# Modulated block of recurrent and sparse-attention branches with normalised output projection

A Trainium2 kernel in Tile, and a series of changes to it. Each change is traced through the code, then its result is given.

The kernel streams `w_in` in steps of up to 1024 columns, splits each into `hi` and `lo` parts, and multiplies them with a split modulated input `U`, ten row blocks (`kb`) in turn. TensorE accumulates each group of a block in one or two `ps` banks, and `post` copies or adds them into the group's `acc` tile in SBUF. The modulation of each block comes from `w_ada` chunks, which are scaled by `c`, summed and added over partitions by a matmul with `ones`; some chunks of the first block go through matmuls with `c` instead. Recurrent, gated and attention branches run as Python generators that `run_bg` advances between and inside steps, with `used` and `live` counting the `slot` ring and the PSUM banks that `ps_x` takes. Tile orders all engines through the tiles they share, and a tile's slot is reused once its readers are done.

## The inputs

The reference program's inputs, by name, type and shape:

~~~text
x: float32 [1, 256, 4096]
c: float32 [1, 4096]
w_ada: float32 [1, 4096, 12288]
b_ada: float32 [1, 12288]
w_in: float32 [1, 4096, 11824]
rg_conv_w: float32 [1, 4, 1024]
rg_conv_b: float32 [1, 1024]
rg_w_a: float32 [1, 8, 128, 128]
rg_b_a: float32 [1, 1024]
rg_w_x: float32 [1, 8, 128, 128]
rg_b_x: float32 [1, 1024]
rg_lambda: float32 [1, 1024]
nsa_pe_k: float32 [1, 32, 128]
nsa_pe_v: float32 [1, 32, 128]
nsa_cmp_w1_k: float32 [1, 4096, 256]
nsa_cmp_w2_k: float32 [1, 256, 128]
nsa_cmp_w1_v: float32 [1, 4096, 256]
nsa_cmp_w2_v: float32 [1, 256, 128]
hg_lower_bounds: float32 [1, 1024]
hg_norm_g: float32 [1, 128]
w_out: float32 [1, 4096, 4096]
ln_g: float32 [1, 4096]
ln_b: float32 [1, 4096]
~~~

## The kernel

This version passes the check below. Parts that the changes do not touch are left out, as marked.

~~~python
import functools
import math
from contextlib import ExitStack
import numpy as np
import concourse.bass as bass
import concourse.tile as tile
from concourse import mybir
from concourse._compat import with_exitstack
FT = mybir.dt.float32
FR = mybir.dt.float32r
I32 = mybir.dt.int32
AF = mybir.ActivationFunctionType
OP = mybir.AluOpType
AX = mybir.AxisListType
P = 128
T = 256
DM = 4096
NKT = DM // P
HD = 128
N_CMP = 15
CMP_LEN = 32
SCALE = HD ** -0.5
SLOPES = [2.0 ** (-8.0 * h / 16) for h in range(1, 17)]
ALPHA = 2.0 ** 0.25
LN_EPS = 1e-5
RMS_EPS = 1e-6
BIG = 1e30
KB = [2, 2, 2, 3, 3] + [4] * 5
KB0 = [sum(KB[:i]) for i in range(len(KB))]
NKB = len(KB)
GROUPS = (
    [("kc", 0, 4096, 256, "nt"), ("vc", 0, 4352, 256, "nt")]
    + [("rg_g", i, 1024 + 256 * i, 256, "nt") for i in range(4)]
    + [("rg_x", i, 256 * i, 256, "nt") for i in range(4)]
    + [("hg_q", i, 7728 + 256 * i, 256, "nt") for i in range(4)]
    + [("hg_g", i, 10800 + 256 * i, 256, "nt") for i in range(4)]
    + [g for i in range(4) for g in (("hg_f", i, 8752 + 256 * i, 256, "nt"),
                                     ("hg_i", i, 9776 + 256 * i, 256, "tn"))]
    + [("ks", 0, 4608, 256, "nt"),
       ("nsa_q", 7, 2048 + 256 * 7, 256, "nt"), ("kw", 0, 5120, 256, "nt"), ("vw", 0, 5376, 304, "tn")]
    + [("nsa_g", i, 5680 + 256 * i, 256, "nt") for i in range(8)]
    + [("nsa_q", i, 2048 + 256 * i, 256, "nt") for i in range(7)]
    + [("vs", 0, 4864, 256, "tn")]
)
SILU = ("rg_g", "hg_q", "hg_g", "nsa_g")
def chunks(kb):
    n, out, cur, o = KB[kb], [], [], 0
    for g in GROUPS:
        m = max(1, min(n, 1024 // g[3]))
        for a in range(0, n, m):
            b = min(n, a + m)
            if o + (b - a) * g[3] > 1024:
                out.append((cur, o))
                cur, o = [], 0
            cur.append((g, a, b, o))
            o += (b - a) * g[3]
    out.append((cur, o))
    return out
def ada_blocks():
    out = []
    for kb, n in enumerate(KB):
        a, b = KB0[kb] * P, (KB0[kb] + n) * P
        out.append(([(DM + a, DM + b), (a, b)], max(1, 4 // n)))
    for i in range(8):
        out.append(([(2 * DM + 512 * i, 2 * DM + 512 * (i + 1))], 2))
    return [(r, sum(b - a for a, b in r), m) for r, m in out]
PARTS = [[0, 1, 2, 3, 12], [13, 14, 15, 4, 5], [6, 7, 8, 9, 10, 11]]
NB = 8
_PK = {}
_o = 0
for _n, _w in (("c", 32), ("conv_w", 32), ("conv_b", 8), ("b_a", 8), ("b_x", 8),
               ("lam", 8), ("lb", 8), ("g", 1), ("pe_k", 32), ("pe_v", 32), ("b_mod", 2 * NKT)):
    _PK[_n] = (_o, _o + _w)
    _o += _w
PACK_W = _o
PAD_W, SHIFT_W = 8, 48
TABLES = {AF.Sigmoid: "sigmoid", AF.Exp: "exp", AF.Sqrt: "sqrt"}
class Meter:
    def __init__(self, eng, fixed, rate):
        self.eng, self.fixed, self.rate, self.owed, self.given, self.table = eng, fixed, rate, 0.0, 0, None
    def __getattr__(self, name):
        f = getattr(self.eng, name)
        def call(*a, **k):
            o = k["out"] if "out" in k else a[0]
            table = TABLES.get(a[2]) if name == "activation" else None
            if table and table != self.table:
                self.table = table
                self.owed += 1.3
            self.given += 1
            self.owed += self.fixed + self.rate * math.prod(o.shape[1:])
            return f(*a, **k)
        return call
    def pass_time(self, us):
        self.owed = max(0.0, self.owed - us)
class Step:
    def __init__(self, kind, off, w, split=True):
        self.kind, self.off, self.w, self.split = kind, off, w, split
        self.work = []
        self.raw = self.hi = self.lo = None
@with_exitstack
def trunk(ctx: ExitStack, tc: tile.TileContext, pack, xT, xz, w_ada, b_row, w_in, w_out, rg_w, w1, w2,
# ... lines 102 to 108 left out
    consts = ctx.enter_context(tc.tile_pool(name="consts", bufs=1))
    strm = ctx.enter_context(tc.tile_pool(name="strm", bufs=1))
    ring = ctx.enter_context(tc.tile_pool(name="ring", bufs=1))
    psum = ctx.enter_context(tc.tile_pool(name="psum", bufs=1, space=bass.MemoryType.PSUM))
    NRING, NRAW, NSPL, NRA = 62, 4, 4, 4
    NPS = 5
    cnt = [0]
    live = [0]
    def nm(s):
        cnt[0] += 1
        return f"{s}_{cnt[0]}"
    used = [0]
    def drop(n=1):
        used[0] -= n
    def slot(name, shape, dt=FT):
        used[0] += 1
        return ring.tile(shape, dt, name=nm(name), tag="slot", bufs=NRING)
    def ps_mm():
        return psum.tile([P, 512], FT, name=nm("mm"), tag="ps", bufs=8)
    def ps_x():
        live[0] += 1
        assert live[0] <= NPS
        return psum.tile([P, 512], FT, name=nm("ps"), tag="ps", bufs=8)
    def ps_free(n=1):
        live[0] -= n
    def flat(arr, off, inner, parts=P):
        return bass.AP(tensor=arr.tensor, offset=arr.offset + off, ap=[[inner, parts], [1, inner]])
    pk = consts.tile([P, PACK_W], FT, name="pk")
    nc.sync.dma_start(pk, pack)
    def vec(n, i=None):
        a, b = _PK[n]
        return pk[:, a:b] if i is None else pk[:, a + i:a + i + 1]
    ones = consts.tile([P, P], FT, name="ones")
    dve.memset(ones, 1.0)
    ident = consts.tile([P, P], FT, name="ident")
    pool.memset(ident, 1.0)
    pool.affine_select(out=ident, in_=ident, pattern=[[-1, P]], compare_op=OP.is_equal, fill=0.0,
                            base=0, channel_multiplier=1)
    eps_ln = consts.tile([P, 1], FT, name="eps_ln")
    dve.memset(eps_ln, LN_EPS)
    eps_rms = consts.tile([P, 1], FT, name="eps_rms")
    dve.memset(eps_rms, RMS_EPS)
    consts.tile([P, PAD_W], FT, name="pad")
    ring.tile([P, SHIFT_W], FT, name="shift", tag="shift", bufs=1)
    late = {}
    def late_consts():
        dist = consts.tile([P, T], FT, name="dist")
        pool.iota(dist, pattern=[[-1, T]], base=P, channel_multiplier=1,
                       allow_small_or_imprecise_dtypes=True)
        yield 0
        pool.affine_select(out=dist, in_=dist, pattern=[[-1, T]], compare_op=OP.is_ge, fill=BIG,
                                base=P, channel_multiplier=1)
        yield 0
        late["dist"] = dist
        dc = consts.tile([P, 2, N_CMP], FT, name="dc")
        pool.iota(dc, pattern=[[P, 2], [-16, N_CMP]], base=-(CMP_LEN - 1), channel_multiplier=1,
                       allow_small_or_imprecise_dtypes=True)
        yield 0
        pool.affine_select(out=dc, in_=dc, pattern=[[P, 2], [-16, N_CMP]], compare_op=OP.is_ge,
                                fill=BIG, base=-(CMP_LEN - 1), channel_multiplier=1)
        yield 0
        cb = consts.tile([P, 16, 2, N_CMP], FT, name="cb")
        for h in range(16):
            dve.tensor_scalar(cb[:, h], dc, -SLOPES[h] / SCALE, None, op0=OP.mult)
            yield 0
        late["cb"] = cb
        vm = consts.tile([P, 1], FT, name="vm")
        pool.memset(vm, 1.0)
        yield 0
        pool.affine_select(out=vm, in_=vm, pattern=[[0, 1]], compare_op=OP.is_ge, fill=0.0,
                                base=-(CMP_LEN - 1), channel_multiplier=1)
        yield 0
        late["vm"] = vm
        masks = {}
        for L in (1, 2, 4, 8, 16, 32, 64):
            m = consts.tile([P, 64 // L, L], FT, name=f"mask{L}")
# ... lines 185 to 192 left out
            masks[L] = m
        late["masks"] = masks
        lam = vec("lam")
        tm = [consts.tile([P, 8], FT, name=f"sp{i}") for i in range(6)]
        ab, e, w, w2_, s, mx = tm
# ... lines 198 to 200 left out
        yield 0
        dve.tensor_scalar(w, e, 2.0, None, op0=OP.add)
        yield 0
        dve.reciprocal(w2_, w)
# ... lines 205 to 211 left out
        for kk in range(17, 0, -2):
            dve.tensor_mul(s, s, w2_)
            dve.tensor_scalar(s, s, 1.0 / kk, None, op0=OP.add)
            yield 0
        dve.tensor_mul(s, s, w)
        yield 0
        dve.tensor_scalar(mx, lam, -1.0, 0.0, op0=OP.mult, op1=OP.max)
        yield 0
        dve.scalar_tensor_tensor(s, s, 2.0, mx, op0=OP.mult, op1=OP.add)
        yield 0
        for n_, f_ in (("m8", -8.0), ("p4", 4.0)):
            late[n_] = consts.tile([P, 8], FT, name=n_)
            dve.tensor_scalar(late[n_], s, f_, None, op0=OP.mult)
            yield 0
        lb = vec("lb")
        lbm, lbe, lbs = (consts.tile([P, 8], FT, name=f"lb{i}") for i in range(3))
        dve.tensor_max(lbm, lb, lb)
# ... lines 229 to 238 left out
        yield 0
        dve.tensor_scalar(lbe, lbm, -1.0, 1.0, op0=OP.mult, op1=OP.add)
        yield 0
        late["lb"], late["lb1"] = lbm, lbe
    U = {}
    def load_x(kb):
        tiles = []
        for a in range(0, KB[kb], 2):
            n = min(2, KB[kb] - a)
            x_ = slot("xT", [P, n, T])
            k0 = KB0[kb] + a
            nc.sync.dma_start(x_, bass.AP(tensor=xT.tensor, offset=xT.offset + k0 * T,
                                          ap=[[NKT * T, P], [1, n * T]]))
            tiles.append((x_, n))
        return tiles
    def make_u(kb, xt, sc, sh):
        a = 0
        for x_, n in xt:
            for i in range(n):
                dve.tensor_scalar(x_[:, i], x_[:, i], sc[:, a + i:a + i + 1], sh[:, a + i:a + i + 1],
                                        op0=OP.mult, op1=OP.add)
            uh = slot("uh", [P, n, T], FR)
            ul = slot("ul", [P, n, T], FR)
            act.copy(uh, x_)
            dve.tensor_sub(ul, x_, uh)
            drop()
            for i in range(n):
                U[KB0[kb] + a + i] = (uh[:, i], ul[:, i])
            a += n
            yield 0
    ADA = ada_blocks()
    ada_off = np.cumsum([0] + [DM * w for _, w, _ in ADA]).tolist()
    ada_state = {}
    def ada_load(b, i, tag="ra"):
        _, w, m = ADA[b]
        raw = strm.tile([P, m, w], FT, name=nm(tag), tag=tag, bufs=NRA if tag == "ra" else NRAW)
        nc.sync.dma_start(raw.rearrange("p m w -> p (m w)"), flat(w_ada, ada_off[b] + i * m * P * w, m * w))
        return raw
    def ada_begin(b):
        _, w, m = ADA[b]
        ada_state[b] = [ps_x() for _ in range(0, w, 512)]
    pending = []
    cur, tick = [0], [0]
    n_cmp = [0]
    def ada_chunk(b, i, now, tag="ra"):
        while len(pending) + n_cmp[0] >= NRA:
            ada_sum()
        pending.append((now, b, i, ada_load(b, i, tag), cur[0]))
    def ada_sum():
        _, b, i, raw, _ = pending.pop(0)
        _, w, m = ADA[b]
        acc = ada_state[b]
        for j in range(m):
            c_ = vec("c", i * m + j)
            for q, ps in enumerate(acc):
                r_ = raw[:, j, q * 512:min(w, (q + 1) * 512)]
                n = r_.shape[-1]
                if i == 0 and j == 0:
                    dve.tensor_scalar(ps[:, :n], r_, c_, None, op0=OP.mult)
                else:
                    dve.scalar_tensor_tensor(ps[:, :n], r_, c_, ps[:, :n], op0=OP.mult, op1=OP.add)
        if b >= NKB and i == NKT // m - 1:
            fibers.append([gate_end(b - NKB), 1, 0, 0, tick[0] + GATE_WAIT])
    def ada_on_pe(raw, first):
        _, w, m = ADA[0]
        if first:
            ada_state["pe"] = ps_x()
        for j in range(m):
            for q in range(w // P):
                nc.tensor.matmul(ada_state["pe"][:, q:q + 1], lhsT=raw[0][:, j, q * P:(q + 1) * P],
                                 rhs=vec("c", raw[1] * m + j), start=first and j == 0 and q == 0,
                                 stop=False, skip_group_check=True)
    def ada_end(kb, xt=None):
        n = KB[kb]
        xt = xt or load_x(kb)
        while any(r_[1] == kb for r_ in pending):
            ada_sum()
        acc = []
        for q, ps in enumerate(ada_state.pop(kb)):
            m = min(512, 2 * n * P - 512 * q)
            t_ = strm.tile([P, 512], FT, name=nm("aacc"), tag="aacc", bufs=2)
            act.copy(t_[:, :m], ps[:, :m])
            ps_free()
            acc += [t_[:, o:o + P] for o in range(0, m, P)]
        yield 1
        pp = ada_state.pop("pe") if kb == 0 else ps_x()
        for q in range(2 * n):
            nc.tensor.matmul(pp[:, q:q + 1], lhsT=acc[q], rhs=ones[:, 0:1],
                             start=kb > 0, stop=True, skip_group_check=kb == 0)
        yield 0
        md = consts.tile([P, 8], FT, name=nm("md"), tag="md", bufs=2)
        dve.tensor_add(md[:, :2 * n], pp[:, :2 * n], vec("b_mod")[:, 2 * KB0[kb]:2 * KB0[kb] + 2 * n])
        ps_free()
        dve.tensor_scalar(md[:, :n], md[:, :n], 1.0, None, op0=OP.add)
        yield from make_u(kb, xt, md[:, :n], md[:, n:])
    gate1 = [None] * 8
    def gate_end(i):
        g_ = slot("gate", [P, 512])
        nc.sync.dma_start(g_, bass.AP(tensor=b_row.tensor, offset=b_row.offset + i * 512, ap=[[0, P], [1, 512]]))
        acc = strm.tile([P, 512], FT, name=nm("aacc"), tag="aacc", bufs=2)
        act.copy(acc, ada_state.pop(NKB + i)[0])
        ps_free()
        yield 1, PE_GAP
        pp = ps_x()
        nc.tensor.matmul(pp, lhsT=ones, rhs=acc, start=True, stop=True)
        yield 0
        dve.scalar_tensor_tensor(g_, pp, 1.0, g_, op0=OP.add, op1=OP.add)
        ps_free()
        gate1[i] = g_
        yield 0
    steps = []
    ACC = {}
    done = set()
    n_post = [0]
    gl = consts.tile([P, 2, 48], FT, name="gl")
    off = 0
    for kb in range(NKB):
        state = {}
        for items, width in chunks(kb):
# ... lines 358 to 361 left out
            for g, a, b, o in items:
                def mm(st=st, g=g, a=a, b=b, o=o, kb=kb, state=state):
                    name, i, _, w, lay = g
                    k0 = KB0[kb] + a
                    hi, lo = (t_[:, o:o + (b - a) * w].rearrange("p (k w) -> p k w", w=w) for t_ in (st.hi, st.lo))
                    if a == 0:
                        state[name, i] = [ps_mm() for _ in range(2 if w > 256 else 1)]
                    ps = state[name, i]
                    for j in range(2):
                        dst = ps[j][:, :w] if w > 256 else ps[0][:, j * 256:(j + 1) * 256]
                        for k in range(b - a):
                            uh, ul = U[k0 + k]
                            s, e = a + k == 0, a + k == KB[kb] - 1
                            if lay == "nt":
                                wh, wl = hi[:, k, j * P:(j + 1) * P], lo[:, k, j * P:(j + 1) * P]
                                seq = ((wh, uh), (wh, ul), (wl, uh))
# ... lines 378 to 381 left out
                            for n_, (l_, r_) in enumerate(seq):
                                nc.tensor.matmul(dst, lhsT=l_, rhs=r_, start=s and n_ == 0, stop=e and n_ == 2)
                        yield
                def post(g=g, b=b, kb=kb, state=state):
# ... lines 386 to 388 left out
                    key = (name, i)
                    ps = state.pop(key)
                    if kb == 0:
                        ACC[key] = slot("acc", [P, 2, 256])
                    acc = ACC[key]
                    if w > 256:
                        pairs = [(x_, ps[j][:, c0:c1]) for j in range(2)
                                 for x_, c0, c1 in ((acc[:, j], 0, 256), (gl[:, j], 256, 304))]
                    else:
                        pairs = [(acc.rearrange("p a b -> p (a b)"), ps[0])]
                    n_post[0] += 1
                    for x_, p_ in pairs:
                        if kb == 0:
                            act.copy(x_, p_)
                        elif w == 256 and n_post[0] % EVAC[KB[kb]] == EVAC[KB[kb]] - 1:
                            t_ = strm.tile([P, 512], FT, name=nm("ev"), tag="ev", bufs=2)
                            act.copy(t_, p_)
                            pool.tensor_add(x_, t_, x_)
                        else:
                            dve.tensor_add(x_, p_, x_)
                    if kb == NKB - 1:
                        if name in SILU:
                            t_ = strm.tile([P, 2, 256], FT, name=nm("ev"), tag="ev", bufs=2)
                            act.activation(t_, acc, AF.Sigmoid)
                            pool.tensor_mul(acc, acc, t_)
                        done.add(key)
                st.work.append((mm, post))
    n_win = len(steps)
# ... lines 417 to 419 left out
    CMP = {}
    def cmp_step(which, c):
        st = Step("cmp", (which * 8 + c) * P * 1024, 1024, split=False)
        st.which = which
        def mm():
            s_ = CMP[which]
            if c == 0:
                s_["ph"] = ps_x()
            for i in range(4):
                l = 4 * c + i
                for hf in range(2):
                    nc.tensor.matmul(s_["ph"][:, hf * 256:hf * 256 + 2 * N_CMP],
                                     lhsT=st.raw[:, i * 256 + hf * P:i * 256 + (hf + 1) * P],
                                     rhs=s_["kpe"][l // 16][:, l % 16].rearrange("p a b -> p (a b)"),
                                     start=(l == 0 and hf == 0), stop=(l == CMP_LEN - 1 and hf == 1),
                                     skip_group_check=True)
                if i == 1:
                    yield
            n_cmp[0] -= 1
            done.add(("cmp", which, c))
            yield
        def post():
            if c < 7:
                return
            s_ = CMP[which]
            h_ = consts.tile([P, 2, 2 * N_CMP], FT, name=f"cmp_h{which}")
            sg = strm.tile([P, 2, 256], FT, name=nm("ev"), tag="ev", bufs=2)
            ph = s_["ph"].rearrange("p (a b) -> p a b", a=2)[:, :, :2 * N_CMP]
            act.activation(sg[:, :, :2 * N_CMP], ph, AF.Sigmoid)
            dve.tensor_mul(h_, ph, sg[:, :, :2 * N_CMP])
            ps_free()
            drop(2)
            s_["h"] = h_
            done.add(("cmp_h", which))
        st.work.append((mm, post))
        return st
    def cmp_prep(which):
        src = ACC.pop(("vc" if which else "kc", 0))
        pe = vec("pe_v" if which else "pe_k")
        kv = src.rearrange("p g (j b) -> p b g j", b=16)
        kpe = []
        for a in range(2):
            t_ = slot("kpe", [P, 16, 2, N_CMP])
            for g in range(2):
                dve.tensor_add(t_[:, :, g], kv[:, :, g, a:a + N_CMP],
                               pe[:, 16 * a:16 * a + 16, None].to_broadcast([P, 16, N_CMP]))
                yield 0
            kpe.append(t_)
        CMP[which] = {"kpe": kpe}
        drop(1)
        yield 0
    def cmp_fin():
        w2s = slot("w2s", [P, 2, 2, P])
        nc.sync.dma_start(w2s.rearrange("p a b c -> p (a b c)"), flat(w2, 0, 512))
        kcT = consts.tile([P, 2 * N_CMP], FT, name="kcT")
        vcm = consts.tile([N_CMP, 2, P], FT, name="vcm")
        yield 1
        pk_ = ps_x()
        for hf in range(2):
            nc.tensor.matmul(pk_[:, :2 * N_CMP], lhsT=w2s[:, 0, hf], rhs=CMP[0]["h"][:, hf],
                             start=hf == 0, stop=hf == 1)
        for g in range(2):
            for hf in range(2):
                nc.tensor.matmul(pk_[:N_CMP, 128 + g * P:128 + (g + 1) * P],
                                 lhsT=CMP[1]["h"][:, hf, g * N_CMP:(g + 1) * N_CMP],
                                 rhs=w2s[:, 1, hf], start=hf == 0, stop=hf == 1)
        act.copy(kcT, pk_[:, :2 * N_CMP])
        act.copy(vcm, pk_[:N_CMP, 128:128 + 2 * P])
        ps_free()
        drop()
        late["kcT"], late["vcm"] = kcT, vcm
        act.activation(gl, gl, AF.Sigmoid)
        dve.tensor_scalar(gl[:, 0, 0:48:3], gl[:, 0, 0:48:3], late["vm"], None, op0=OP.mult)
        done.add("nsa_ready")
        yield 0
    YT = {}
    def finish_y(pair, y):
        yh = slot("yh", [P, 2, T], FR)
        yl = slot("yl", [P, 2, T], FR)
        act.copy(yh, y)
        yield 0
        pool.tensor_sub(yl, y, yh)
        drop()
        yield 0, PE_GAP
        YT[pair] = (yh, yl)
        yield 0
    def rg_fiber(p):
        ws = slot("rgw", [P, 2, 2, P])
        nc.sync.dma_start(ws.rearrange("p a j e -> p (a j e)"), flat(rg_w, p * P * 512, 512))
        x = ACC.pop(("rg_x", p))
        y = slot("rgy", [P, 2, T])
        for j in range(2):
            n = 2 * p + j
# ... lines 513 to 573 left out
    def hg_fiber(p):
# ... lines 575 to 598 left out
        A, B = (slot("hgA", [P, 4, P]) for _ in range(2))
# ... lines 600 to 605 left out
        L = 1
# ... lines 607 to 664 left out
        rs = consts.tile([P, 4], FT, name=nm("rs"), tag="rs", bufs=2)
# ... lines 666 to 679 left out
    def nsa_fiber(p):
# ... lines 681 to 686 left out
        sm = consts.tile([P, 32], FT, name=nm("sm"), tag="sm", bufs=LANES[2] + 1)
        lc = consts.tile(n4, FT, name=nm("lc"), tag="lc", bufs=LANES[2] + 1)
        E, e0s = [], []
        def scores(j):
            s1, s0 = ps_x(), ps_x()
            for b in range(2):
                nc.tensor.matmul(s1[:, b * T:(b + 1) * T], lhsT=q[:, j, P:], rhs=kk[b][:, g], start=True, stop=True)
                nc.tensor.matmul(s0[:, b * P:(b + 1) * P], lhsT=q[:, j, :P], rhs=kk[b][:, g, :P],
                                 start=True, stop=True)
            return s1, s0
# ... lines 697 to 713 left out
        def exps(j):
            e0, e1 = E[j]
            mx, su = sm[:, 8 + 8 * j:12 + 8 * j], sm[:, 12 + 8 * j:16 + 8 * j]
            for x, e in ((0, e0), (1, e1)):
                for b in range(2):
                    i = 2 * x + b
                    act.activation(e[:, b], e[:, b], AF.Exp, bias=mx[:, i:i + 1], scale=SCALE,
                                         accum_out=su[:, i:i + 1])
        def scales(j):
            h = 2 * p + j
            su = sm[:, 12 + 8 * j:16 + 8 * j]
            dve.reciprocal(su, su)
            dve.tensor_mul(su.rearrange("p (x b) -> p x b", x=2), su.rearrange("p (x b) -> p x b", x=2),
                                 gl[:, :, 3 * h + 1:3 * h + 3])
        def weights(j):
            su = sm[:, 12 + 8 * j:16 + 8 * j]
            for x, e in enumerate(E[j]):
                for b in range(2):
                    i = 2 * x + b
                    dve.tensor_scalar(e[:, b], e[:, b], su[:, i:i + 1], None, op0=OP.mult)
# ... lines 734 to 778 left out
        def turn(j, b):
            e0, e1 = E[j]
            pt = ps_x()
            nc.tensor.transpose(pt[:, 0:P], e0[:, b], ident)
            nc.tensor.transpose(pt[:, P:2 * P], e1[:, b, :P], ident)
            nc.tensor.transpose(pt[:, 2 * P:3 * P], e1[:, b, P:], ident)
            return pt
        def bring(pt):
            eT = slot("eT", [P, 3, P])
            act.copy(eT.rearrange("p a b -> p (a b)"), pt[:, :3 * P])
            ps_free()
            return eT
        def pv(po, j, b, eT):
            o = po[:, j * T:(j + 1) * T]
            v0, v1 = (vv[b][:, x, g * P:(g + 1) * P] for x in range(2))
            nc.tensor.matmul(o, lhsT=v0, rhs=eT[:, 0:2], start=b == 0, stop=False)
            nc.tensor.matmul(o[:, P:], lhsT=v1, rhs=eT[:, 2], start=False, stop=False)
            if b == 1:
                nc.tensor.matmul(o, lhsT=vcm[:, g], rhs=pcT[:N_CMP, j * T:(j + 1) * T], start=False, stop=True)
# ... lines 798 to 832 left out
    Z, XZ = {}, {}
    stats = consts.tile([P, 2, NB, 6], FT, name="stats")
    off_o = 0
    wout_steps = []
    LP = len(PARTS) - 1
    for pi, part in enumerate(PARTS):
        for nb in range(NB):
            state = {}
            for ci, pr in enumerate(part):
                st = Step("wout", off_o, 1024)
                off_o += P * 1024
                st.pr, st.part = pr, pi
                def mm(st=st, pi=pi, nb=nb, ci=ci, pr=pr, state=state, part=part):
                    if ci == 0 and pi == LP:
                        for x in range(2):
# ... lines 848 to 865 left out
                def post(x, pi=pi, nb=nb, ci=ci, state=state, part=part, between=None):
# ... lines 867 to 884 left out
                    elif (2 * nb + x) % Z_ACT == Z_ACT - 1:
                        t_ = strm.tile([P, 512], FT, name=nm("ev"), tag="ev", bufs=2)
# ... lines 887 to 906 left out
    N = len(order)
    src_of = {"win": w_in, "wout": w_out, "cmp": w1}
    def load(st):
        if st.kind == "cmp":
            while len(pending) + n_cmp[0] == NRA:
                ada_sum()
            n_cmp[0] += 1
            st.raw = strm.tile([P, 1024], FT, name=nm("ra"), tag="ra", bufs=NRA)
            nc.sync.dma_start(st.raw, flat(w1, st.off, 1024))
            return
        st.raw = strm.tile([P, st.w], FT, name=nm("raw"), tag="raw", bufs=NRAW)
        nc.sync.dma_start(st.raw, flat(src_of[st.kind], st.off, st.w))
    def split(st):
        if not st.split:
            return
        st.hi = strm.tile([P, st.w], FR, name=nm("hi"), tag="hi", bufs=NSPL)
        st.lo = strm.tile([P, st.w], FR, name=nm("lo"), tag="lo", bufs=NSPL)
        m = int(st.w * (1 - POOL_SHARE[st.i >= n_win0])) // 32 * 32
        if m <= 512 and live[0] < HP_PS:
            hp = ps_x()
            act.copy(st.hi, st.raw)
            act.copy(hp[:, :m].bitcast(FR), st.raw[:, :m])
            pool.tensor_sub(st.lo[:, m:], st.raw[:, m:], st.hi[:, m:])
            dve.tensor_sub(st.lo[:, :m], st.raw[:, :m], hp[:, :m])
            ps_free()
            return
        act.copy(st.hi, st.raw)
        pool.tensor_sub(st.lo[:, m:], st.raw[:, m:], st.hi[:, m:])
        dve.tensor_sub(st.lo[:, :m], st.raw[:, :m], st.hi[:, :m])
    n_win0 = last0
    at = {}
    def add_at(i, f):
        at.setdefault(i, []).append(f)
# ... lines 940 to 956 left out
    def when(x):
        return g0 + x * even + slow * min(1.0, max(0.0, (x - PAUSE[0]) / (PAUSE[1] - PAUSE[0])))
# ... lines 959 to 972 left out
    def ease(now):
        while pending and (pending[0][0] <= now - (TOL if pending[0][1] >= NKB else AGE)
                           or (dve.owed < SLACK and pending[0][4] <= now - SOON)):
            ada_sum()
    add_at(first_of[3] + 10, lambda: fibers.append([late_consts(), 0, 0, 0, 0]))
    GB = {}
    def load_gb(row, i):
        t_ = GB[row, i] = slot("gb", [P, 512])
        nc.sync.dma_start(t_, bass.AP(tensor=ln_gb.tensor, offset=ln_gb.offset + row * DM + i * 512,
                                      ap=[[0, P], [1, 512]]))
# ... lines 983 to 987 left out
    def load_rows():
        for j in range(NB // 2):
            rows.append(strm.tile([P, 1024], FT, name=nm("rows"), tag="ra", bufs=NRA))
            pool.memset(rows[j], 0.0)
            nc.sync.dma_start(rows[j][0:2], bass.AP(tensor=ln_gb.tensor, offset=ln_gb.offset + j * 1024,
                                                    ap=[[DM, 2], [1, 1024]]))
        for _ in range(2):
            rows.append(strm.tile([P, P], FT, name=nm("lw"), tag="ev", bufs=2))
            pool.memset(rows[-1], 0.0)
            pool.memset(rows[-1][0:2], 1.0)
# ... lines 998 to 1004 left out
    for which in range(2):
        waiting.append(([("vc", 0), ("cmp", 0, 4)] if which else [("kc", 0)], 0, 2, lambda which=which: cmp_prep(which), 3))
    waiting.append(([("cmp_h", 0), ("cmp_h", 1), ("vw", 0)], 0, 1, cmp_fin, 2))
    for p in range(8):
        waiting.append((["nsa_ready", ("nsa_q", p), ("nsa_g", p), ("ks", 0), ("kw", 0), ("vs", 0), ("vw", 0)],
                        1, 4, lambda p=p: nsa_fiber(p), 2))
    lanes = [[w_ for w_ in waiting if w_[4] == n] for n in range(4)]
    heavy = [[], [], [], []]
    def advance(rec):
        now = tick[0]
        if now < rec[4] or rec[1] > NPS - live[0]:
            return True
        try:
            u0, w0 = used[0], [e.given for e in engines]
            r_ = next(rec[0])
            rec[3] += used[0] - u0
            r_ = r_ if isinstance(r_, tuple) else (r_, 1)
            owed = max([e.owed for e, w_ in zip(engines, w0) if e.given > w_], default=0.0)
            rec[1], rec[4] = r_[0], now + max(1, math.ceil((owed + AFTER[r_[1] > 1]) / HALF))
            if len(r_) > 2:
                rec[2] = r_[2]
            return True
        except StopIteration:
            return False
    def lane_of(st):
        if st.kind == "cmp":
            return 3
        pr = st.pr
        return 0 if pr < 4 else 2 if pr < 12 else 1
    def lapse(us):
        for e in engines:
            e.pass_time(us)
    def run_bg(force=None):
        tick[0] += 1 if cur[0] >= n_win0 else 2
        fibers[:] = [r_ for r_ in fibers if advance(r_)]
        for n, (lane, busy) in enumerate(zip(lanes, heavy)):
            for r_ in list(busy):
                if n != force and max(dve.owed, act.owed) > MAY_OWE:
                    continue
                if not advance(r_):
                    busy.remove(r_)
            while len(busy) < LANES[n] and lane and tick[0] >= since[n] + STAGGER[n] and not (0 < n < 3 and lanes[n - 1]):
                need, first, cost, mk, _ = lane[0]
                if (all(x in done for x in need)
                        and used[0] + cost + sum(max(0, r_[2] - r_[3]) for h_ in heavy for r_ in h_) <= NRING - SPARE):
                    lane.pop(0)
                    since[n] = tick[0]
                    busy.append([mk(), first, cost, 0, 0])
                else:
                    break
    ada_begin(0)
    x0 = load_x(0)
    for i in range(NKT // ADA[0][2]):
        if i % ON_PE == ON_PE - 1:
            raw = ada_load(0, i)
            ada_on_pe((raw, i), i == ON_PE - 1)
        else:
            ada_chunk(0, i, 0, "raw")
            ada_sum()
    for _ in ada_end(0, x0):
        pass
    SA = NSPL - 1
    AHEAD = NRAW + SA
    for i in range(min(AHEAD, N)):
        load(order[i])
        if i < SA:
            split(order[i])
        for f in at.pop(i - LEAD, []):
            f()
    posts = []
    junk = consts.tile([P, 1], FT, name="junk")
    at_cmp[:] = pos[id(cs[0])] - 3, pos[id(cs[-1])]
    for i in range(N):
        st, cur[0] = order[i], i
        if i + SA < N:
            split(order[i + SA])
        if i + AHEAD < N and order[i + AHEAD].split:
            load(order[i + AHEAD])
        if i + CMP_AHEAD < N and not order[i + CMP_AHEAD].split:
            load(order[i + CMP_AHEAD])
        for f in at.pop(i, []):
            f()
        turns = 0
        while st.kind != "win" and not (
                st.which in CMP and live[0] < NPS if st.kind == "cmp" else st.pr in YT):
            n_ = sum(map(len, heavy))
            run_bg(lane_of(st))
            lapse(HALF)
            turns += 1
            if turns > 40:
                if pending:
                    ada_sum()
                ada_loads(i)
            if not n_ and not any(heavy) or turns > 3000:
                raise RuntimeError(f"stuck at {i}: {used} {live} {[list(map(len, x)) for x in (lanes, heavy)]} {len(fibers)} {len(pending)} {st.kind}")
        for mm, post in st.work:
            for h_, _ in enumerate(mm()):
                if h_ == 0:
                    if posts:
                        posts.pop(0)()
                    if i >= n_win0:
                        lapse(HALF)
                        run_bg()
            if st.kind == "wout":
                post(0)
                posts.append(functools.partial(post, 1))
            else:
                posts.append(post)
        if st.kind == "win" and (order[i + 1].kind == "wout" or
                                 (order[i + 1].kind == "win" and order[i + 1].kb != st.kb)):
            drop(2 * ((KB[st.kb] + 1) // 2))
        lapse(HALF if i >= n_win0 else HALF * st.w / 512)
        run_bg()
        ease(i)
        ada_loads(i)
    mv = consts.tile([P, 2, 2], FT, name="mv")
    nmean = consts.tile([P, 2], FT, name="nmean")
    def moments(x):
        dve.bn_aggr(mv[:, x], stats[:, x])
        act.activation(mv[:, x, 1:2], mv[:, x, 1:2], AF.Sqrt, bias=eps_ln)
    def prepare(x):
        dve.reciprocal(mv[:, x, 1:2], mv[:, x, 1:2])
        dve.scalar_tensor_tensor(nmean[:, x:x + 1], mv[:, x, 0:1], -1.0, mv[:, x, 1:2], op0=OP.mult, op1=OP.mult)
        pr = ps_x()
        nc.tensor.matmul(pr[0:1, :P], lhsT=nmean[:, x:x + 1], rhs=ident, start=True, stop=True)
        act.copy(rows[-1 - x][0:1], pr[0:1, :P])
        ps_free()
    def by_pool(x, i):
        z = Z[x, i]
        act.activation(z, z, AF.Identity, bias=nmean[:, x:x + 1], scale=mv[:, x, 1:2])
        pool.tensor_mul(z, z, GB[0, i])
        pool.tensor_add(z, z, GB[1, i])
        return out[x, i], z
    def by_rows(x, i):
        z, pb = Z[x, i], ps_x()
        nc.tensor.matmul(pb, lhsT=rows[-1 - x], rhs=rows[i // 2][:, i % 2 * 512:i % 2 * 512 + 512], start=True, stop=True)
        dve.scalar_tensor_tensor(z, z, mv[:, x, 1:2], pb, op0=OP.mult, op1=OP.add)
        ps_free()
        nc.sync.dma_start(out[x, i], z)
    act.activation(junk, eps_ln, AF.Sqrt)
    moments(0)
    posts.pop(0)(between=lambda: prepare(0))
    moments(1)
    for x in range(2):
        slow = [by_pool(x, i) for i in BY_POOL]
        todo = [i for i in range(NB) if i not in BY_POOL]
        for n, i in enumerate(todo):
            by_rows(x, i)
            if x == 0 and n == 1:
                prepare(1)
            if n % 3 == 2 and slow:
                nc.sync.dma_start(*slow.pop(0))
GB_AHEAD = 4
BY_POOL = (0, 4)
LEAD = 5
HP_PS = 4
RG_COST = 4
Z_ACT = 1
ON_PE = 5
AGE = 3
LANES = (2, 3, 3, 1)
STAGGER = (0, 0, 8, 0)
CMP_FROM = 5
CMP_AHEAD = 3
GATE_WAIT = 4
MAY_OWE = 2.5
PE_GAP = 2
RG_GAP = 2
HG_GAP = 1
GATE_FROM = 2
GATE_TO = 30
PAUSE = (0.1, 0.3, 0)
EARLY = (1, 8)
TOL = 8
SLACK = 0.8
SOON = 4
HALF = 1.28
AFTER = (0.2, 1.5)
EVAC = {1: 2, 2: 2, 3: 3, 4: 1000}
POOL_SHARE = (0.55, 0.5)
SPARE = 0
MARGIN = 5
END_AT = 6
def _layouts(i):
# ... lines 1189 to 1194 left out
    lay["pack"] = np.concatenate(
        [col(f("c")[0]), conv, col(f("rg_conv_b")[0]),
         col(f("rg_b_a")[0]), col(f("rg_b_x")[0]), col(f("rg_lambda")[0]), col(f("hg_lower_bounds")[0]),
         col(f("hg_norm_g")[0]), f("nsa_pe_k")[0].T, f("nsa_pe_v")[0].T]
        + [col(b_ada[a:b]) for r, _, _ in ada_blocks()[:NKB] for a, b in r], axis=1)
    lay["xT"] = x.T.reshape(NKT, P, T).transpose(1, 0, 2).reshape(P, NKT * T)
    lay["xz"] = x.reshape(2, P, NB, 512).transpose(2, 0, 1, 3).reshape(-1)
    w = f("w_ada")[0]
    parts = []
    for r, width, m in ada_blocks():
        sub = np.concatenate([w[:, a:b] for a, b in r], axis=1)
        parts.append(sub.reshape(NKT // m, m, P, width).transpose(0, 2, 1, 3).reshape(-1))
    rows = [b_ada[a:b] for r, _, _ in ada_blocks()[NKB:] for a, b in r]
    lay["w_ada"] = np.concatenate(parts)
    lay["b_row"] = np.concatenate(rows)
# ... lines 1210 to 1231 left out
def kernel(**inputs):
# ... lines 1233 to 1236 left out
    for name, a in _layouts(inputs).items():
        a = np.ascontiguousarray(a)
        arrays[f"in_{name}_dram"] = a
        args.append(nc.dram_tensor(f"in_{name}_dram", a.shape, mybir.dt.from_np(a.dtype), kind="ExternalInput").ap())
    args.append(nc.dram_tensor("out_0_dram", (2, NB, P, 512), FT, kind="ExternalOutput").ap())
# ... lines 1242 to 1247 left out
~~~

## The check

Each version is built for the chip and then run in the instruction-level simulator with its race detector on. The run must end, and the outputs must be finite and agree with the reference within bounds. A version can fail by a data race (a PSUM bank conflict among them), a semaphore race, a deadlock, NaN or inf, wrong values, a read of memory that it has not written, or a refusal by the build. The simulator fills memory that was never written with NaN and refuses most reads of bytes that still belong to an earlier tile. Tile gives a tile its slot at its first write; tiles of one tag take their slots in the order in which the code first writes them, while other ready work may be reordered; a deadlock over slots is found when the kernel is built.

## Change 1, to the kernel above

~~~diff
--- before.py
+++ after.py
@@ -1160,7 +1160,8 @@
 HP_PS = 4
 RG_COST = 4
 Z_ACT = 1
-ON_PE = 5
+ON_PE = 3
+N_IDLE = 8
 AGE = 3
 LANES = (2, 3, 3, 1)
 STAGGER = (0, 0, 8, 0)
~~~

The change lowers `ON_PE` from 5 to 3, so that more chunks of the first block go through `ada_on_pe`, and defines `N_IDLE`. Two things are to be checked: whether the sums in `ada_state["pe"]` stay intact from the one `start` matmul to those in `ada_end`, and whether the `ra` tiles of the `ada_on_pe` chunks can share four slots.

`ADA[0]` is 512 wide with `m` equal to 2, so the loop makes 16 trips, and `i % ON_PE == ON_PE - 1` now picks trips 2, 5, 8, 11 and 14. Trip 2 takes `ada_state["pe"]`, and its matmul at `j == 0`, `q == 0` is the only one with `start`. The Trainium skill's PSUM page states that such a matmul clears the written-bits of its bank over the quadrants it writes, here all four, and that a matmul without it overwrites where the bit is clear and adds where it is set. Columns 1 to 3 therefore begin with an overwrite. Everything later adds, and so do the four matmuls of `ada_end`, where `start=kb > 0` is false. Trip 0 still goes to `ada_chunk`, so the VectorE sum keeps its initial `tensor_scalar`.

The five picked chunks take `ra` tiles through `ada_load(0, i)`; the other eleven use `raw`. An `ra` tile is read only by the eight matmuls right after its load. The fifth tile needs one earlier tile's slot, and those matmuls wait for nothing that follows, so four slots serve.

Verdict: it passes the check.

Result: the version passed the check.

## Change 2, on top of change 1

~~~diff
--- before.py
+++ after.py
@@ -271,7 +271,7 @@
     ada_state = {}
     def ada_load(b, i, tag="ra"):
         _, w, m = ADA[b]
-        raw = strm.tile([P, m, w], FT, name=nm(tag), tag=tag, bufs=NRA if tag == "ra" else NRAW)
+        raw = strm.tile([P, m, w], FT, name=nm(tag), tag=tag, bufs=4)
         nc.sync.dma_start(raw.rearrange("p m w -> p (m w)"), flat(w_ada, ada_off[b] + i * m * P * w, m * w))
         return raw
     def ada_begin(b):
@@ -1054,21 +1054,29 @@
                     break
     ada_begin(0)
     x0 = load_x(0)
+    tags = [t_ for t_ in ("raw", "hi", "lo", "ra") for _ in range(4)]
     for i in range(NKT // ADA[0][2]):
         if i % ON_PE == ON_PE - 1:
-            raw = ada_load(0, i)
+            raw = ada_load(0, i, tags[i])
             ada_on_pe((raw, i), i == ON_PE - 1)
         else:
-            ada_chunk(0, i, 0, "raw")
+            ada_chunk(0, i, 0, tags[i])
             ada_sum()
-    for _ in ada_end(0, x0):
-        pass
+    end0 = ada_end(0, x0)
+    next(end0)
     SA = NSPL - 1
     AHEAD = NRAW + SA
     for i in range(min(AHEAD, N)):
         load(order[i])
         if i < SA:
             split(order[i])
+        if i == 0:
+            next(end0)
+            idle = ps_mm()
+            for _ in range(N_IDLE):
+                nc.tensor.matmul(idle[:, :P], lhsT=ident, rhs=ident, start=True, stop=True)
+            for _ in end0:
+                pass
         for f in at.pop(i - LEAD, []):
             f()
     posts = []
~~~

The change spreads the first block's loads over tags `raw`, `hi`, `lo` and `ra`, and runs `end0` in pieces among the first loads and splits, with `N_IDLE` matmuls into `idle`. Two things are to be checked: whether each slot those loads hold is released before `load` and `split` need it, and whether `idle`, not counted in `live`, leaves enough `ps` banks.

`tags` lists `raw`, `hi`, `lo` and `ra` four times each, and the loop makes 16 trips, so every chunk has its own slot; `bufs=4` equals `NRAW`, `NSPL` and `NRA`. Five chunks are read by the matmuls of `ada_on_pe`, eleven by the `ada_sum` after their `ada_chunk`. All these readers stand before `end0` is created. `load(order[0])` then asks for a fifth `raw` tile and `split(order[0])` for a fifth `hi` and `lo`. The tiles they replace have only earlier readers, which wait for nothing later, so the slots come free. `for _ in end0` fills `U` in the pass `i == 0`, before any step's `mm` reads it.

The first `next(end0)` copies the VectorE sum out and calls `ps_free()`, which leaves `live[0]` at 1 for `ada_state["pe"]`. `split` adds `hp` and returns it. With the tile of `ada_begin(0)`, `idle` is therefore the fourth `ps` tile taken, in eight banks. Its eight matmuls have no reader and stand before the first accumulator of a step, so its bank is free again for the three that `NPS` leaves to the steps.

Verdict: it passes the check.

Result: the version passed the check.

## Change 3, on top of change 2

~~~diff
--- before.py
+++ after.py
@@ -172,6 +172,10 @@
             dve.tensor_scalar(cb[:, h], dc, -SLOPES[h] / SCALE, None, op0=OP.mult)
             yield 0
         late["cb"] = cb
+        sel = consts.tile([P, 32], FT, name="sel")
+        dve.tensor_reduce(sel, ident.rearrange("p (a m) -> p m a", a=4), axis=AX.X, op=OP.add)
+        yield 0
+        late["sel"] = sel
         vm = consts.tile([P, 1], FT, name="vm")
         pool.memset(vm, 1.0)
         yield 0
@@ -277,6 +281,8 @@
     def ada_begin(b):
         _, w, m = ADA[b]
         ada_state[b] = [ps_x() for _ in range(0, w, 512)]
+        if b in ON_PE:
+            dve.memset(ada_state[b][0], 0.0)
     pending = []
     cur, tick = [0], [0]
     n_cmp = [0]
@@ -288,7 +294,14 @@
         _, b, i, raw, _ = pending.pop(0)
         _, w, m = ADA[b]
         acc = ada_state[b]
-        for j in range(m):
+        if b in ON_PE:
+            for j in range(2):
+                for h in range(2):
+                    o = 32 * (2 * j + h)
+                    nc.tensor.matmul(acc[0][o:o + 1, h * 256:h * 256 + 256], lhsT=vec("c", i * 2 + j),
+                                     rhs=raw[:, j, h * 256:h * 256 + 256], start=i == 0, stop=i == NKT // 2 - 1,
+                                     skip_group_check=True)
+        for j in range(m if b not in ON_PE else 0):
             c_ = vec("c", i * m + j)
             for q, ps in enumerate(acc):
                 r_ = raw[:, j, q * 512:min(w, (q + 1) * 512)]
@@ -299,15 +312,6 @@
                     dve.scalar_tensor_tensor(ps[:, :n], r_, c_, ps[:, :n], op0=OP.mult, op1=OP.add)
         if b >= NKB and i == NKT // m - 1:
             fibers.append([gate_end(b - NKB), 1, 0, 0, tick[0] + GATE_WAIT])
-    def ada_on_pe(raw, first):
-        _, w, m = ADA[0]
-        if first:
-            ada_state["pe"] = ps_x()
-        for j in range(m):
-            for q in range(w // P):
-                nc.tensor.matmul(ada_state["pe"][:, q:q + 1], lhsT=raw[0][:, j, q * P:(q + 1) * P],
-                                 rhs=vec("c", raw[1] * m + j), start=first and j == 0 and q == 0,
-                                 stop=False, skip_group_check=True)
     def ada_end(kb, xt=None):
         n = KB[kb]
         xt = xt or load_x(kb)
@@ -321,10 +325,10 @@
             ps_free()
             acc += [t_[:, o:o + P] for o in range(0, m, P)]
         yield 1
-        pp = ada_state.pop("pe") if kb == 0 else ps_x()
+        pp = ps_x()
         for q in range(2 * n):
             nc.tensor.matmul(pp[:, q:q + 1], lhsT=acc[q], rhs=ones[:, 0:1],
-                             start=kb > 0, stop=True, skip_group_check=kb == 0)
+                             start=True, stop=True)
         yield 0
         md = consts.tile([P, 8], FT, name=nm("md"), tag="md", bufs=2)
         dve.tensor_add(md[:, :2 * n], pp[:, :2 * n], vec("b_mod")[:, 2 * KB0[kb]:2 * KB0[kb] + 2 * n])
@@ -427,14 +431,9 @@
                 s_["ph"] = ps_x()
             for i in range(4):
                 l = 4 * c + i
-                for hf in range(2):
-                    nc.tensor.matmul(s_["ph"][:, hf * 256:hf * 256 + 2 * N_CMP],
-                                     lhsT=st.raw[:, i * 256 + hf * P:i * 256 + (hf + 1) * P],
-                                     rhs=s_["kpe"][l // 16][:, l % 16].rearrange("p a b -> p (a b)"),
-                                     start=(l == 0 and hf == 0), stop=(l == CMP_LEN - 1 and hf == 1),
-                                     skip_group_check=True)
-                if i == 1:
-                    yield
+                nc.tensor.matmul(s_["ph"][32 * i:32 * i + 32, :256], lhsT=s_["kpe"][l // 16][:, l % 16],
+                                 rhs=st.raw[:, i * 256:(i + 1) * 256], start=c == 0, stop=c == 7,
+                                 skip_group_check=True)
             n_cmp[0] -= 1
             done.add(("cmp", which, c))
             yield
@@ -459,9 +458,10 @@
         kv = src.rearrange("p g (j b) -> p b g j", b=16)
         kpe = []
         for a in range(2):
-            t_ = slot("kpe", [P, 16, 2, N_CMP])
+            t_ = slot("kpe", [P, 16, 2 * N_CMP + 2])
+            dve.memset(t_, 0.0)
             for g in range(2):
-                dve.tensor_add(t_[:, :, g], kv[:, :, g, a:a + N_CMP],
+                dve.tensor_add(t_[:, :, 16 * g:16 * g + N_CMP], kv[:, :, g, a:a + N_CMP],
                                pe[:, 16 * a:16 * a + 16, None].to_broadcast([P, 16, N_CMP]))
                 yield 0
             kpe.append(t_)
@@ -1056,12 +1056,8 @@
     x0 = load_x(0)
     tags = [t_ for t_ in ("raw", "hi", "lo", "ra") for _ in range(4)]
     for i in range(NKT // ADA[0][2]):
-        if i % ON_PE == ON_PE - 1:
-            raw = ada_load(0, i, tags[i])
-            ada_on_pe((raw, i), i == ON_PE - 1)
-        else:
-            ada_chunk(0, i, 0, tags[i])
-            ada_sum()
+        ada_chunk(0, i, 0, tags[i])
+        ada_sum()
     end0 = ada_end(0, x0)
     next(end0)
     SA = NSPL - 1
@@ -1110,7 +1106,7 @@
                 if h_ == 0:
                     if posts:
                         posts.pop(0)()
-                    if i >= n_win0:
+                    if i >= n_win0 and st.kind != "cmp":
                         lapse(HALF)
                         run_bg()
             if st.kind == "wout":
@@ -1168,8 +1164,8 @@
 HP_PS = 4
 RG_COST = 4
 Z_ACT = 1
-ON_PE = 3
-N_IDLE = 8
+ON_PE = 0, NKB, NKB + 1
+N_IDLE = 4
 AGE = 3
 LANES = (2, 3, 3, 1)
 STAGGER = (0, 0, 8, 0)
~~~

The change sums the blocks in `ON_PE` by matmuls into four rows of `acc[0]`, and accumulates `cmp` products in four partition groups of `ph` from a padded `kpe`. Two things are to be checked: whether the rest of `acc[0]` is zero when the matmuls with `ones` sum it, and whether `post` reads `ph` in the layout that the `cmp` matmuls write.

For a block in `ON_PE`, `ada_begin` sets all 512 columns of `acc[0]` to zero. `ada_sum` then writes rows 0 and 64 in columns 0 to 255, and rows 32 and 96 in columns 256 to 511. The Trainium skill's PSUM page states that a start clears bits and not data, and that the inactive partitions of a written quadrant keep theirs. The rest stays zero, and `ones` adds the `j` = 0 and `j` = 1 rows of each column.

The `cmp` matmuls write `s_["ph"][32 * i:32 * i + 32, :256]`, so columns 256 to 511 of that tile have no writer. `post` still views `ph` as two halves and takes `:2 * N_CMP` of each: columns 0 to 29 and 256 to 285. `act.activation(sg[:, :, :2 * N_CMP], ph, AF.Sigmoid)` reads both. `ps_x` and `ps_mm` share the eight `ps` banks, so the second range still belongs to the tile that held the bank before.

A second fault is that columns 0 to 29 hold separate sums per `i`, with hidden units along columns, whereas `h_` wants them on partitions. That would show only in later values; the simulator refuses the read first.

Verdict: it reads memory that it has not written, or goes out of bounds.

Result: the version read memory that it had not written, or went out of bounds.

~~~text
RuntimeError: Attempt to read data for psum tensor ps_2390_13864 (id: 819) accessed memory that's potentially conflicting with
  - mm_2363_13664 (line 127, id: 811)
~~~
